# A change to a kernel

A Trainium2 kernel in raw Bass. Each change is traced through the code before it is run; then its result is given, and at the end why.

## The inputs

From the reference program:

~~~python
D_MODEL = 1024
BATCH = 1
SEQ = 1024
DEPTH = 2
GRID_W = 64
CTX_LEN = 256
N_MIXERS = 3
Q_BLOCK = 128
ROPE_THETA = 10000.0
NORM_EPS = 1e-6
GQA_HEAD_DIM = 128
GQA_HEADS = D_MODEL // GQA_HEAD_DIM
GQA_KV_HEADS = GQA_HEADS // 4
GQA_GROUP = GQA_HEADS // GQA_KV_HEADS
GQA_WIDTH = GQA_HEADS * GQA_HEAD_DIM
GQA_KV_WIDTH = GQA_KV_HEADS * GQA_HEAD_DIM
GQA_PROJ = 2 * GQA_WIDTH + 2 * GQA_KV_WIDTH
NA_HEAD_DIM = 64
NA_HEADS = D_MODEL // NA_HEAD_DIM
NA_WIDTH = NA_HEADS * NA_HEAD_DIM
NA_KH = 8
NA_KW = 16
NA_PROJ = 4 * NA_WIDTH
MLA_HEADS = 8
MLA_Q_LORA = 512
MLA_KV_LORA = 256
MLA_NOPE = 128
MLA_ROPE = 64
MLA_V = 128
MLA_WIDTH = MLA_HEADS * MLA_V
MLA_PROJ = MLA_Q_LORA + MLA_KV_LORA + MLA_ROPE + MLA_WIDTH
kernel_name = 'hybrid_gqa_natten_mla_prefix_dit'
_drawn_inputs = setup_inputs
def setup_inputs(seed: int = 0) -> dict:
    key = jax.random.key(seed)
    ks = jax.random.split(key, 24)
    f32 = jnp.float32
    D = D_MODEL
    n_a = len(range(0, DEPTH, N_MIXERS))
    n_b = len(range(1, DEPTH, N_MIXERS))
    n_c = len(range(2, DEPTH, N_MIXERS))
    def dense(k, shape):
        return jax.random.normal(k, shape, f32) * shape[-2] ** -0.5
    def gain(k, shape):
        return 1.0 + 0.05 * jax.random.normal(k, shape, f32)
    return {
        'x': jax.random.normal(ks[0], (BATCH, SEQ, D), f32),
        'c': jax.random.normal(ks[1], (BATCH, D), f32),
        'ctx': jax.random.normal(ks[2], (BATCH, CTX_LEN, D), f32),
        'c_ctx': jax.random.normal(ks[3], (D,), f32),
        'mod_w': 0.5 * dense(ks[4], (DEPTH, D, 3 * D)),
        'mod_b': 0.01 * jax.random.normal(ks[5], (DEPTH, 3 * D), f32),
        'norm_g': gain(ks[6], (DEPTH, D)),
        'final_g': gain(ks[7], (D,)),
        'ga_w_in': dense(ks[8], (n_a, D, GQA_PROJ)),
        'ga_q_g': gain(ks[9], (n_a, GQA_HEAD_DIM)),
        'ga_k_g': gain(ks[10], (n_a, GQA_HEAD_DIM)),
        'ga_w_out': dense(ks[11], (n_a, GQA_WIDTH, D)),
        'na_w_in': dense(ks[12], (n_b, D, NA_PROJ)),
        'na_rpb': 0.1 * jax.random.normal(ks[13], (n_b, NA_HEADS, 2 * NA_KH - 1, 2 * NA_KW - 1), f32),
        'na_w_out': dense(ks[14], (n_b, NA_WIDTH, D)),
        'mla_w_in': dense(ks[15], (n_c, D, MLA_PROJ)),
        'mla_q_g': gain(ks[16], (n_c, MLA_Q_LORA)),
        'mla_kv_g': gain(ks[17], (n_c, MLA_KV_LORA)),
        'mla_w_uq': dense(ks[18], (n_c, MLA_Q_LORA, MLA_HEADS * (MLA_NOPE + MLA_ROPE))),
        'mla_w_ukv': dense(ks[19], (n_c, MLA_KV_LORA, MLA_HEADS * (MLA_NOPE + MLA_V))),
        'mla_w_out': dense(ks[20], (n_c, MLA_WIDTH, D)),
    }
def setup_inputs(seed=0):
    import zlib
    import numpy as np
    out = dict(_drawn_inputs(seed))
    spreads = {}
    factors = {'ctx': 3.382, 'mod_b': 8.0, 'norm_g': 8.0, 'ga_q_g': 8.0, 'ga_k_g': 8.0, 'na_rpb': 8.0}
    for name, (base, spread) in spreads.items():
        noise = np.random.default_rng([zlib.crc32(name.encode()), seed]).standard_normal(out[name].shape)
        drawn = base * np.exp(spread * noise) if base else spread * noise
        out[name] = __import__('jax').numpy.asarray(drawn.astype(out[name].dtype))
    for name, factor in factors.items():
        out[name] = (out[name] * factor).astype(out[name].dtype)
    return out
~~~

## The kernel

This version passes the check below. Parts that the changes do not touch are left out, as marked.

~~~python
from contextlib import ExitStack, contextmanager
import numpy as np
import concourse.bass as bass
from concourse import mybir
ALU = mybir.AluOpType
ACT = mybir.ActivationFunctionType
F32 = mybir.dt.float32
F32R = mybir.dt.float32r
I32 = mybir.dt.int32
AX = mybir.AxisListType.X
P = 128
D = 1024
KT = D // P
NCTX, NLAT = 256, 1024
T = NCTX + NLAT
TT = T // P
# ... lines 17 to 19 left out
THETA = 10000.0
HD = 128
QH, KVH = 8, 2
GROUP = QH // KVH
NH, ND = 16, 64
# ... lines 25 to 29 left out
STRIPS, HALVES = 4, 2
# ... lines 31 to 38 left out
PAIRS = NH // 2
UNITS = STRIPS * PAIRS
STEPS = 4 * UNITS
ALL_CHUNKS = [(0, NCTX), (NCTX, 512), (NCTX + 512, 512)]
LAT_CHUNKS = [(NCTX, 512), (NCTX + 512, 512)]
def rope_tables():
    nf = HD // 4
    inv = (np.float32(THETA) ** (-np.arange(nf, dtype=np.float32) / np.float32(nf))).astype(np.float32)
# ... lines 47 to 66 left out
class Core:
# ... lines 68 to 70 left out
        self.free = []
        self.sems, self.old_sems = [], []
    def sb(self, name, shape, dt=F32):
        size = int(np.prod(shape[1:])) * 4
        size = (size + 63) // 64 * 64
        for r in self.free:
            if r[0] + size <= r[1]:
                at = r[0]
                r[0] += size
                return self.nc.alloc_sbuf_tensor_at(name, shape, dt, offset=at)
        raise ValueError(f"{name}: {size} bytes in {self.free}")
    def ps(self, name, shape):
        return self.stack.enter_context(self.nc.psum_tensor(name, shape, F32))
    def sem(self, name):
        self.sems.append(self.nc.alloc_semaphore(name=name))
        return self.sems[-1]
    @contextmanager
    def block(self):
        with self.nc.Block() as block:
            old = self.old_sems
# ... lines 91 to 95 left out
        for sem in old:
# ... lines 97 to 101 left out
        self.free = [[self.BASE + int(a * 1024), self.BASE + int(b * 1024)] for a, b in ranges]
# ... lines 103 to 105 left out
        self.stack, self.free = keep
    @contextmanager
    def place(self, *ranges):
        keep = self.free
        self.free = [[self.BASE + int(a * 1024), self.BASE + int(b * 1024)] for a, b in ranges]
        yield
        self.free = keep
class NormSteps:
    PARTS = [(0, NCTX, 1), (NCTX, NLAT, 0)]
    def __init__(self, c, consts, l, xt, hi, lo, mod, sums, t_, rb):
        self.consts, self.l, self.xt, self.hi, self.lo, self.mod, self.sums = consts, l, xt, hi, lo, mod, sums
        self.t_, self.rb = t_, rb
        self.root, self.inv = c.sb(f"root{l}", [P, TT]), c.sb(f"inv{l}", [P, TT])
        self.summed, self.rooted, self.recd, self.spread = (
            c.sem(f"{x}{l}") for x in ("summed", "rooted", "recip_done", "inv_spread"))
# ... lines 121 to 128 left out
    def spread_inverses(self, pe):
        pe.wait_ge(self.recd, 1)
        for t in range(TT):
            at = t * P + (512 - NCTX if t >= CT else 0)
            last = pe.transpose(self.rb[:, at // 512, at % 512:at % 512 + P],
                                self.inv[:, t:t + 1].broadcast_to([P, P]), self.consts["ident"][:, :])
        last.then_inc(self.spread, 1)
# ... lines 136 to 160 left out
class FirstWeights:
# ... lines 162 to 169 left out
    def split(self, pool, half):
        raw, hi, lo = (b[:, :, half * P:(half + 1) * P] for b in self.wbuf)
# ... lines 172 to 178 left out
        self.io, self.consts, self.mod, self.cols, self.banks = io, consts, mod, cols, banks
        self.row, self.w, self.halves = rows, bufs, halves
        self.loaded = [c.sem(f"wside_loaded{tag}_{i}") for i in range(len(bufs))]
        self.mm, self.rows, self.turned, self.colsd, self.gains = (c.sem(f"{x}{tag}") for x in (
            "side_mm", "side_rows", "side_turned", "side_cols", "side_gains"))
    def load(self, sp, g):
        half, n = g % 2, len(self.w)
# ... lines 186 to 188 left out
        at = j * D + b * 512
# ... lines 190 to 192 left out
        u, half, n = g // 2, g % 2, len(self.w)
# ... lines 194 to 216 left out
        at = KT * j + 4 * b
# ... lines 218 to 230 left out
        self.io, self.mod, self.cols, self.banks, self.sums = io, mod, cols, banks, sums
        self.w, self.halves, self.consts = bufs, halves, consts
# ... lines 233 to 239 left out
        at = j * D + b * 512
# ... lines 241 to 243 left out
        u, half = g // 2, g % 2
# ... lines 245 to 274 left out
        at = KT * j + 4 * b
# ... lines 276 to 286 left out
def norm_and_first_projections(c, io, consts, xt, hi, lo, mod, cols, first, wbuf, qk, kd, khi, klo, vhi, vlo, inv, q_split, w):
    nc = c.nc
    ident, ones, cs = consts["ident"], consts["ones"], consts["silu_cols"]
    raw, whi, wlo = wbuf
    NQK, N = QH + KVH, QH + KVH + KT
    G0, V0 = (QH + KVH + KVH) * HD, (QH + KVH) * HD
    RING = 6
    with c.scope(AREA_SCRATCH):
# ... lines 295 to 328 left out
        selector, rows = consts["selector"], work[:, 0, 0:512]
# ... lines 330 to 334 left out
        gains, rooted, recd = c.sem("gain_ready"), c.sem("qk_rooted"), c.sem("qk_recip")
# ... lines 336 to 348 left out
        with c.block() as block:
            @block.sync
            def _(sp):
# ... lines 352 to 374 left out
                def swap(m):
                    if m < QH:
                        sp.wait_ge(summed, m + 1)
                    else:
                        sp.wait_ge(normed, 3 * (m - QH + 1))
                    for b in range(4):
                        f = b ^ 1
                        sp.dma_start(work[32 * b:32 * b + 32, m % 2, 0:NLAT],
                                     head(m)[32 * f:32 * f + 32, NCTX:]).then_inc(swapped[m % 2], 16)
# ... lines 384 to 705 left out
        at = k0 + shift - c + GRID_W - 1
# ... lines 707 to 715 left out
GQA_N = len(GQA_TILES)
GQA_GROUPS = GQA_N // 2
S_RING = 5
# ... lines 719 to 740 left out
def grouped_attention(c, io, consts, qk, khi, klo, vhi, vlo, inv_qk, q_split, wa, w_out):
# ... lines 742 to 746 left out
    with c.scope(AREA_H, (170, 171)):
# ... lines 748 to 754 left out
        inv = c.sb("inv_sums", [P, 256])
        mx, sums = c.sb("mx", [P, 5, 3]), c.sb("sums", [P, GQA_N, 3])
        top = c.sb("mx_raw", [P, 5])
        nm, tot, rec = c.sb("nm", [P, 5]), c.sb("tot", [P, GQA_N]), c.sb("rec", [P, GQA_N])
        S, TB, O = c.ps("S", [P, S_RING, 512]), c.ps("TB", [P, 2, 512]), c.ps("O", [P, 512])
# ... lines 760 to 762 left out
        totd, recd, gated, invd = c.sem("g_total"), c.sem("g_recip"), c.sem("g_gated"), c.sem("g_inv")
        td, hid, lod = c.sem("g_turned"), c.sem("g_pt_hi"), c.sem("g_pt_lo")
        pvd, od, gl = c.sem("g_pv"), c.sem("g_out"), c.sem("g_gate_in")
# ... lines 766 to 789 left out
        with c.block() as block:
# ... lines 791 to 811 left out
            def _(pe):
# ... lines 813 to 832 left out
                def product(h, kv, gr, second, k):
# ... lines 834 to 846 left out
                    hi, lo = (cthi, ctlo) if q >= 8 else (pthi[:, (q // 2) % 2, :, :], ptlo[:, (q // 2) % 2, :, :])
# ... lines 848 to 869 left out
            def _(dve):
# ... lines 871 to 888 left out
                def low(h, p, k):
# ... lines 890 to 892 left out
                    hi, lo = pt(p)
# ... lines 894 to 969 left out
            def _(pool):
                def q_low(h, piece, no):
                    a, n = piece
                    pool.wait_ge(q_hi, h * 3 + no + 1)
                    pool.tensor_tensor(qlo[:, a:a + n], qk[:, bass.ds(h, 1), a:a + n].rearrange("p a n -> p (a n)"),
                                       qhi[:, a:a + n], ALU.subtract).then_inc(q_lo, 1)
                def gate(h, gr):
# ... lines 977 to 981 left out
                    pool.tensor_tensor(o, o, g[:, tok:tok + 256], ALU.mult).then_inc(gated, 1)
# ... lines 983 to 996 left out
                def split_weights(k):
# ... lines 998 to 1000 left out
                    pool.tensor_tensor(wa_lo[:, k, :], wa_raw[:, k, :], wa_hi[:, k, :], ALU.subtract).then_inc(wald, 1)
# ... lines 1002 to 1022 left out
    before = sum(4 if kind == "k" else 2 for kind, _ in PAIRS2[:j])
# ... lines 1024 to 1031 left out
def out_and_second_projections(c, io, consts, mod, qk, hi, lo, wa, w1, keys, bias0, w_out, w, w_out1):
    nc = c.nc
    ORDER = [*range(CT, TT), *range(CT)]
    N = TT
# ... lines 1036 to 1044 left out
    with c.scope((203, 203.5)):
        ss, root, inv = c.sb("x1_sums", [P, N]), c.sb("x1_root", [P, N]), c.sb("x1_inv", [P, N])
# ... lines 1047 to 1086 left out
    with c.scope():
        ps = c.ps("p2", [P, PSUM_BANKS, 512])
        wl, whd, wld = [c.sem(f"wo_loaded{k}") for k in range(4)], c.sem("wo_hi"), c.sem("wo_lo")
        ohd, old = c.sem("o_hi_done"), c.sem("o_lo_done")
# ... lines 1091 to 1111 left out
        vh, vl, vmm, voh, vout = (c.sem(x) for x in ("vw2_hi", "vw2_lo", "vmm2", "v2_hi", "v2_lo"))
# ... lines 1113 to 1168 left out
        with c.block() as block:
            @block.sync
            def _(sp):
# ... lines 1172 to 1206 left out
                def v_weights(i):
# ... lines 1208 to 1213 left out
                    else:
                        sp.wait_ge(vl, i - 1)
                    sp.dma_start(v_buffers(i)[0][:, :, :], w[:, 2 * D + 256 * i:2 * D + 256 * i + 256]
                                 .rearrange("(k p) n -> p k n", p=P)).then_inc(vld[i % 2], 16)
                def store(j, i, f=None):
                    kind, m = PAIRS2[j][0], PAIRS2[j][1] + i
                    item = item_of(j, i, f or 0)
                    slot = item % 3
                    if kind == "g":
                        sp.wait_ge(outg, max(gate_block(j, i, x) for x in range(2)) + 1)
                        sp.dma_start(io["gl"][m, :, :], gstage[:, PLACE[slot], 0:NLAT]).then_inc(stored[slot], 16)
# ... lines 1225 to 1229 left out
                    for low in range(2):
                        for a in range(2):
                            rows = slice(64 * low, 64 * low + 64)
# ... lines 1233 to 1235 left out
                            sp.dma_start(io["kq"][m, :, rows, at:at + 256].rearrange("s p n -> p s n"), from_).then_inc(stored[slot], 16)
# ... lines 1237 to 1253 left out
                def last_weights(k):
                    if k == 0:
# ... lines 1256 to 1259 left out
                        sp.wait_ge(vl, 1)
# ... lines 1261 to 1300 left out
                def first_inputs():
                    sp.wait_ge(vmm, 3 * TT)
                    sp.wait_ge(vl, 4)
# ... lines 1304 to 1325 left out
            def _(pe):
# ... lines 1327 to 1341 left out
                def step(n):
                    pe.wait_ge(old, n + 1)
# ... lines 1344 to 1435 left out
                for i in range(VB):
                    _, vwhi, vwlo = v_buffers(i)
                    pe.wait_ge(vl, i + 1)
# ... lines 1439 to 1458 left out
            def _(act):
                def o_high(n):
                    if n >= 2:
                        act.wait_ge(mm, n - 1)
                    act.copy(o_hi[:, n % 2, :, :], qk[:, :, tokens(n)]).then_inc(ohd, 1)
                def w_high(k):
                    act.wait_ge(wl[k], 16)
                    act.copy(wb_hi[:, k, :], wb_raw[:, k, :]).then_inc(whd, 1)
                def gate_row(s):
# ... lines 1468 to 1470 left out
                    act.copy(gate[:, :], ps[:, 6:8, :].rearrange("p a n -> p (a n)")).then_inc(gd, 1)
                def norm(n):
# ... lines 1473 to 1478 left out
                    act.activation(work(n), x_tile(n), ACT.Copy, scale=inv[:, n:n + 1]).then_inc(xnd, 1)
# ... lines 1480 to 1500 left out
                def cast(o):
# ... lines 1502 to 1512 left out
                    act.copy(whi[:, o % SLOTS, :, :], from_).then_inc(w2h, 1)
                def keep(j):
# ... lines 1515 to 1517 left out
                    act.copy(part1[:, :], bank(j, 0)).then_inc(kept, 1)
                def high(j, i, f):
                    kind = PAIRS2[j][0]
                    from_, slot = block_source(j, i, f), item_of(j, i, f) % 3
                    act.wait_ge(stored[slot], stored_by(item_of(j, i, f)))
# ... lines 1523 to 1530 left out
                    if kind == "q":
                        act.activation(placed(stage[:, PLACE[slot], 0:NLAT], f), strips(from_), ACT.Copy, scale=ND ** -0.5).then_inc(outh, 1)
                    elif kind == "g":
                        act.activation(placed(gstage[:, PLACE[slot], 0:NLAT], f), strips(from_), ACT.Silu).then_inc(outg, 1)
# ... lines 1535 to 1539 left out
                def high_ctx(j, i):
# ... lines 1541 to 1544 left out
                    act.copy(cstage[:, 0, :], ps[:, 6 + i, 0:NCTX]).then_inc(cth, 1)
                def v_high(i):
# ... lines 1547 to 1551 left out
                    act.copy(v_buffers(i)[1][:, :, :], v_buffers(i)[0][:, :, :]).then_inc(vh, 1)
                act.wait_ge(t1s, 3)
                act.copy(t1_hi[:, :, :], t1_raw[:, :, :]).then_inc(t1h, 1)
                for j, r, name in OP_OF:
# ... lines 1556 to 1579 left out
                    if o == 2:
                        act.wait_ge(t2s, 2)
                        act.copy(t2_hi[:, :, :], t2_raw[:, :, :]).then_inc(t2h, 1)
                    if o == 4:
                        act.wait_ge(t4s, 2)
                        act.copy(t4_hi[:, :, :], t4_raw[:, :, :]).then_inc(t4h, 1)
                    if o == 7:
                        act.wait_ge(t3s, 2)
                        act.copy(t3_hi, t3_raw).then_inc(t3h, 1)
# ... lines 1589 to 1591 left out
                for u in range(VB * TT):
# ... lines 1593 to 1595 left out
                    if u == 3:
                        act.wait_ge(g1t, 1)
                        act.copy(gate1[:, :], ps[:, 4:6, :].rearrange("p a n -> p (a n)")).then_inc(g1d, 1)
# ... lines 1599 to 1604 left out
            def _(dve):
                def o_low(n):
                    dve.wait_ge(ohd, n + 1)
                    dve.tensor_tensor(o_lo[:, :, tokens(n)], qk[:, :, tokens(n)], o_hi[:, n % 2, :, :],
                                      ALU.subtract).then_inc(old, 1)
                def w_low(k):
                    dve.wait_ge(whd, k + 1)
                    dve.tensor_tensor(wb_lo[:, k, :], wb_raw[:, k, :], wb_hi[:, k, :], ALU.subtract).then_inc(wld, 1)
# ... lines 1613 to 1623 left out
                def reciprocal(n):
                    dve.wait_ge(rtd, n + 1)
                    dve.reciprocal(inv[:, n:n + 1], root[:, n:n + 1]).then_inc(rcd, 1)
                def low(n):
                    dve.wait_ge(hid, n + 1)
                    dve.tensor_tensor(lo[:, :, tokens(n)], scaled[:, :, :], hi[:, :, tokens(n)], ALU.subtract).then_inc(lod, 1)
# ... lines 1630 to 1640 left out
                def t1_sum():
                    dve.wait_ge(lod, N - CT)
                    dve.tensor_tensor(t1_raw[:, :, :], part_of_h(hi, 0, 1), part_of_h(hi, 0, 0), ALU.subtract).then_inc(t1s, 1)
                    dve.wait_ge(t1s, 1)
                    dve.tensor_tensor(t1_raw[:, :, :], t1_raw[:, :, :], part_of_h(lo, 0, 1), ALU.add).then_inc(t1s, 1)
                    dve.wait_ge(t1s, 2)
                    dve.tensor_tensor(t1_raw[:, :, :], t1_raw[:, :, :], part_of_h(lo, 0, 0), ALU.subtract).then_inc(t1s, 1)
                    dve.wait_ge(t1s, 3)
                def t2_sum():
# ... lines 1650 to 1652 left out
                    dve.tensor_tensor(t2_raw[:, :, :], part_of_h(hi, 1, 1), t1_raw[:, :, :], ALU.subtract).then_inc(t2s, 1)
                    dve.wait_ge(t2s, 1)
                    dve.tensor_tensor(t2_raw[:, :, :], t2_raw[:, :, :], part_of_h(lo, 1, 1), ALU.add).then_inc(t2s, 1)
                    dve.wait_ge(t2s, 2)
                def t4_sum():
                    dve.tensor_tensor(t4_raw[:, :, :], part_of_h(hi, 1, 0), t2_raw[:, :, :], ALU.subtract).then_inc(t4s, 1)
                    dve.wait_ge(t4s, 1)
                    dve.tensor_tensor(t4_raw[:, :, :], t4_raw[:, :, :], part_of_h(lo, 1, 0), ALU.add).then_inc(t4s, 1)
                def t3_sum():
                    dve.wait_ge(spilled, 32)
                    dve.wait_ge(mm2, 7)
                    dve.tensor_tensor(t3_raw, t2_raw[:, :, :], part_of_h(hi, 0, 0), ALU.subtract).then_inc(t3s, 1)
                    dve.wait_ge(t3s, 1)
                    dve.tensor_tensor(t3_raw, t3_raw, part_of_h(lo, 0, 0), ALU.subtract).then_inc(t3s, 1)
                    dve.wait_ge(t3s, 2)
                def t_low(to, raw, high, highs, lows):
                    dve.wait_ge(highs, 1)
                    dve.tensor_tensor(to, raw, high, ALU.subtract).then_inc(lows, 1)
                def w_low2(o):
# ... lines 1672 to 1678 left out
                    dve.tensor_tensor(wlo[:, o % SLOTS, :, :], from_, whi[:, o % SLOTS, :, :], ALU.subtract).then_inc(w2l, 1)
# ... lines 1680 to 1708 left out
                def block_low(j, i, f):
# ... lines 1710 to 1712 left out
                    slot, from_ = item_of(j, i, f) % 3, block_source(j, i, f)
                    dve.wait_ge(outh, split_block(j, i, f) + 1)
                    high_, low_ = stage[:, PLACE[slot], 0:NLAT], stage[:, PLACE[slot], NLAT:2 * NLAT]
                    for s in range(STRIPS):
                        if kind == "q":
                            last = dve.scalar_tensor_tensor(
                                out=placed(low_, f)[:, s], in0=strips(from_)[:, s], scalar=ND ** -0.5,
                                in1=placed(high_, f)[:, s], op0=ALU.mult, op1=ALU.subtract)
                        else:
                            to, minus = (x[:, 256 * s:256 * s + 256].rearrange("p (r w) -> p r w", w=KEY_W)
                                         for x in (low_, high_))
                            last = dve.tensor_tensor(to, strip_keys(from_, s), minus, ALU.subtract)
                    last.then_inc(outl, 1)
                def low_ctx(j, i):
                    dve.wait_ge(cth, 2 * keys_before(j) + i + 1)
                    dve.tensor_tensor(cstage[:, 1, :], ps[:, 6 + i, 0:NCTX], cstage[:, 0, :], ALU.subtract).then_inc(ctl, 1)
                def v_low(i):
# ... lines 1730 to 1733 left out
                    dve.tensor_tensor(vwlo[:, :, :], vr[:, :, :], vwhi[:, :, :], ALU.subtract).then_inc(vl, 1)
# ... lines 1735 to 1786 left out
                for u in range(VB * TT):
# ... lines 1788 to 1792 left out
                    dve.tensor_tensor(to[:, :, 1:3, :], ps[:, V_RING[u % len(V_RING)], 0:256]
                                      .rearrange("p (a y z) -> p a y z", a=2, y=2), to[:, :, 0:4:3, :],
                                      ALU.subtract).then_inc(vout, 1)
            @block.gpsimd
            def _(pool):
# ... lines 1798 to 1802 left out
                def split(n):
# ... lines 1804 to 1809 left out
                    pool.tensor_tensor(to[1], from_, to[0], ALU.subtract).then_inc(firstl, 1)
                    pool.wait_ge(firstl, n + 1)
                def combine(o):
# ... lines 1813 to 1821 left out
                    if name == "S2":
                        pool.tensor_tensor(to, before, operand(j, "A11"), ALU.subtract).then_inc(summed, 1)
                    if name == "S3":
                        pool.tensor_tensor(to, operand(j, "A11"), operand(j, "A21"), ALU.subtract).then_inc(summed, 1)
                    if name == "S4":
                        pool.tensor_tensor(to, operand(j, "A12"), operand(j, "A22"), ALU.subtract).then_inc(halfsum, 1)
# ... lines 1828 to 1838 left out
                for k in range(KT):
                    pool.wait_ge(w1l[k], 16)
                    pool.tensor_tensor(w1_raw[:, k, :], w1_raw[:, k, :], gate1[:, :], ALU.mult).then_inc(w1g, 1)
# ... lines 1842 to 1844 left out
                    pool.tensor_tensor(w1_lo[:, k, :], w1_raw[:, k, :], w1_hi[:, k, :], ALU.subtract).then_inc(w1d, 1)
# ... lines 1846 to 1848 left out
KQ = 2 * STRIP_KEYS + 4 * 256
KQ_IN = 2 * STRIP_KEYS + 2 * 256
def neighbourhood_and_out(c, io, consts, keys, bias0, w_hi, w_lo):
    nc = c.nc
    with c.scope((0, 80), (112, 134.5)):
        kc = keys[:, 0:NH * NCTX].rearrange("p (h n) -> p h n", h=NH)
        kq = keys[:, NH * NCTX:].rearrange("p (s n) -> p s n", s=2)
        with c.place((112, 134.5)):
            g = c.sb("gate_in1", [P, 3, 256])
            bias = [bias0, *(c.sb(f"bias_set{i}", [P, HALVES, NKEYS]) for i in (1, 2))]
            prob = c.sb("nprob", [P, 3, NKEYS])
            inv, o = (c.sb(f"n_{x}", [P, 256]) for x in ("inv", "o"))
        vs = c.sb("v_strip", [P, 2, 6, 256], F32R)
        pthi, ptlo = c.sb("npt_hi", [P, 2, 12, P], F32R), c.sb("npt_lo", [P, 2, 12, P], F32R)
        ohi, olo = c.sb("on_hi", [P, 2, PAIRS, 256], F32R), c.sb("on_lo", [P, 2, PAIRS, 256], F32R)
        half = consts["silu_pad"][:, :, :].rearrange("p k n -> p (k n)")
        x, work, gain = c.sb("x_strip", [P, D]), c.sb("x_work", [P, D]), c.sb("final_gain", [P, D])
        nm, sums, rec, ss, mean, rinv, newton = (consts["selector"][:, 8 * i:8 * i + 8] for i in range(7))
    with c.scope():
        S, TB = c.ps("nS", [P, 2, 512]), c.ps("nTB", [P, 2, 512])
        O, acc = c.ps("nO", [P, 2, 512]), c.ps("nacc", [P, 2, 512])
        turnd = c.sem("q_swapped")
        gl, zero = c.sem("gain_in"), c.sem("bias_zeroed")
        qkl, vl = [c.sem(f"qk_in{i}") for i in range(2)], [c.sem(f"v_in{i}") for i in range(2)]
        bl = [c.sem(f"bias_in{i}") for i in range(3)]
        qkd, mxd, expd, recd, td, hid, lod = (c.sem(x_) for x_ in (
            "n_scores", "n_max", "n_exp", "n_recip", "n_turned", "n_pt_hi", "n_pt_lo"))
        pvd, halfd, invd, sumd, gid, od, ohd, old = (c.sem(x_) for x_ in (
            "n_pv", "n_half", "n_inv", "n_summed", "n_gate_inv", "n_gated", "n_o_hi", "n_o_lo"))
# ... lines 1878 to 1888 stand in the diff
        SETS = 3
        def S_(a, n):
            return S[:, :, :].rearrange("p b n -> p (b n)")[:, a:a + n]
        def place(p):
            u = p // 4
            return u // PAIRS, u % PAIRS, (p // 2) % 2, p % 2, u % 2
        def key_pieces(p):
            _, i, a, f, slot = place(p)
            own = NH * NCTX + KQ * slot + STRIP_KEYS * a + P * f
# ... lines 1898 to 1901 left out
        def rows(a):
            return slice(64 * a, 64 * a + 64)
# ... lines 1904 to 1914 left out
        END = STEPS + 32 + O1 + 4
        with c.block() as block:
            @block.sync
            def _(sp):
                def bias_in(gr):
                    s, i, a, _, _ = place(2 * gr)
# ... lines 1921 to 1923 left out
                def kq_in(u):
                    s, i, slot = u // PAIRS, u % PAIRS, u % 2
                    if u >= 2:
                        sp.wait_ge(qkd, 4 * (u - 2) + 4)
                    sp.dma_start(kq[:, slot, 0:KQ_IN].bitcast(F32), io["kq"][i, s]).then_inc(qkl[slot], 16)
                def vg_in(u):
                    s, i, slot = u // PAIRS, u % PAIRS, u % 2
                    if u >= 2:
                        sp.wait_ge(pvd, 2 * (u - 2) + 2)
                    for r in range(4):
                        sp.dma_start(vs[KEY_W * r:KEY_W * r + KEY_W, slot, 0:4, :].bitcast(F32),
# ... lines 1935 to 1941 stand in the diff
                bias_in(1)
                for u in range(UNITS):
                    if u + 1 < UNITS:
                        kq_in(u + 1)
                        bias_in(2 * u + 2)
                    vg_in(u)
                    if u + 1 < UNITS:
                        bias_in(2 * u + 3)
                    if u == PAIRS + 2:
                        sp.dma_start(gain[:, :], io["final_g"].rearrange("(a d) -> a d", a=1).broadcast_to([P, D])).then_inc(gl, 16)
            @block.tensor
            def _(pe):
                def scores(p):
                    s, i, a, f, slot = place(p)
                    if p % 4 == 0 and p:
                        pe.wait_ge(qkl[slot], 16 * (p // 8 + 1))
# ... lines 1958 to 1961 left out
                    q1, q2 = kq[:, slot, at:at + P], kq[:, slot, at + 512:at + 512 + P]
# ... lines 1963 to 1966 left out
                def turn(p, k):
                    _, _, _, f, _ = place(p)
                    b0, n, _ = turns(f, k)
                    if k == 0:
                        pe.wait_ge(expd, p + 1)
                    if p:
                        pe.wait_ge(lod, 2 * (p - 1) + k + 1)
                    for b in range(n):
# ... lines 1975 to 1993 stand in the diff
                    work_ = [[(4, 4, 0, 256), (5, 5, 0, 256), (1, 1, 0, 256)],
                             [(2, 2, 0, 256), (0, 0, 0, P), (3, 3, P, P)]][second]
                    for n, (j, v, at, width) in enumerate(work_):
                        stat = vs[:, slot, v, a * P:(a + 1) * P]
                        first, final = not second and n == 0, second and n == 2
                        pe.matmul(to[:, at:at + width], stat, hi[:, 256 * j + at:256 * j + at + width], start=first, stop=False)
                        last = pe.matmul(to[:, at:at + width], stat, lo[:, 256 * j + at:256 * j + at + width], start=False, stop=final)
                    if second:
                        last.then_inc(pvd, 1)
                def out_project(tile, b, k):
                    s, f = tile // 2, tile % 2
                    if f == 0 and b == 0:
                        pe.wait_ge(old, PAIRS * s + k + 1)
# ... lines 2007 to 2009 left out
                    h, l = (o_[:, s % 2, k, f * P:(f + 1) * P] for o_ in (ohi, olo))
                    pe.matmul(acc[:, b, :], h, w_hi[:, k, cols], start=(k == 0), stop=False)
                    pe.matmul(acc[:, b, :], h, w_lo[:, k, cols], start=False, stop=False)
                    last = pe.matmul(acc[:, b, :], l, w_hi[:, k, cols], start=False, stop=(k == PAIRS - 1))
                    last.then_inc(om, 1)
                for p in range(END):
                    q = p - LAG
                    if p < STEPS:
                        scores(p)
                    if 0 <= q < STEPS:
                        turn(q, 0)
                        turn(q, 1)
                    gr = (p - PV + 1) // 2
                    if 0 <= gr < STEPS // 2:
                        product(gr, (p - PV + 1) % 2 == 1)
# ... lines 2025 to 2027 left out
            def _(act):
# ... lines 2029 to 2033 left out
                def high(p, k):
                    _, _, _, f, _ = place(p)
                    _, n, j = turns(f, k)
                    act.wait_ge(td, 2 * p + k + 1)
                    if k == 0 and f == 0 and p // 2 >= 2:
                        act.wait_ge(pvd, p // 2 - 1)
                    act.copy(pthi[:, p // 2 % 2, j:j + 2 * n - 1:2, :],
                             TB[:, k, 0:n * P].rearrange("p (b q) -> p b q", q=P)).then_inc(hid, 1)
                def fold(gr):
# ... lines 2043 to 2051 stand in the diff
                        act.wait_ge(st, 16 * tile)
                    act.activation(work[:, :], x_of(tile), ACT.Square, scale=D ** -0.5,
                                   accum_out=ss[:, tile:tile + 1]).then_inc(sqd, 1)
                    if tile >= LATE:
                        act.wait_ge(sqd, tile + 1)
                        act.activation(mean[:, tile:tile + 1], ss[:, tile:tile + 1], ACT.Sqrt,
                                       bias=consts["eps"][:, :]).then_inc(late, 1)
                def x_in(tile):
                    if tile >= TILES - 2:
                        act.wait_ge(mxd, STEPS - 4 + 2 * (tile - TILES + 2))
# ... lines 2062 to 2072 left out
                for p in range(END):
                    q = p - LAG
                    if p == 4 * PAIRS + 2:
                        x_in(0)
                    if 0 <= p - 1 < STEPS:
                        exps(p - 1)
                    if 0 <= q < STEPS:
                        high(q, 0)
# ... lines 2081 to 2086 stand in the diff
                    for later in (4, 6):
                        done = o_step(p - later)
                        if not (done and done[1] == 1 and done[2] == PAIRS - 1 and (later == 4) == (done[0] >= LATE)):
                            continue
                        x_out(done[0])
                        if done[0] + 1 < TILES - 2:
                            x_in(done[0] + 1)
                    if p == STEPS + 1:
                        act.activation(mean[:, TILES - 1:TILES], consts["eps"][:, :], ACT.Sqrt).then_inc(switched, 1)
                        act.wait_ge(switched, 1)
                    if p in (STEPS - 2, STEPS):
                        x_in(TILES - 2 + (p - STEPS + 2) // 2)
# ... lines 2099 to 2102 left out
            def _(dve):
                def biggest(p):
                    _, _, _, f, _ = place(p)
# ... lines 2106 to 2111 left out
                    dve.wait_ge(qkd, p + 1)
                    if p >= 3:
                        dve.wait_ge(td, 2 * (p - 3) + 2)
                    dve.tensor_tensor_reduce(out=prob[:, p % 3, :], in0=S_(512 - NCTX, NKEYS), in1=bias[gr % SETS][:, f, :],
                                             scale=-1.0, scalar=3e38, op0=ALU.add, op1=ALU.min,
                                             accum_out=nm[:, p % 4:p % 4 + 1]).then_inc(mxd, 1)
                def reciprocal(p):
                    dve.wait_ge(expd, p + 1)
                    dve.reciprocal(rec[:, p % 8:p % 8 + 1], sums[:, p % 8:p % 8 + 1]).then_inc(recd, 1)
                def low(p, k):
                    _, _, _, f, _ = place(p)
                    _, n, j = turns(f, k)
                    dve.wait_ge(hid, 2 * p + k + 1)
                    to = slice(j, j + 2 * n - 1, 2)
                    dve.tensor_tensor(ptlo[:, p // 2 % 2, to, :], TB[:, k, 0:n * P].rearrange("p (b q) -> p b q", q=P),
                                      pthi[:, p // 2 % 2, to, :], ALU.subtract).then_inc(lod, 1)
                def unite(gr):
                    _, _, a, _, _ = place(2 * gr)
                    dve.wait_ge(halfd, gr + 1)
                    dve.tensor_tensor(half[rows(a), :], O[rows(a), gr % 2, 0:256], half[rows(a), :], ALU.add).then_inc(sumd, 1)
                def residual(tile, b):
                    dve.wait_ge(om, 16 * tile + 8 * b + 8)
# ... lines 2134 to 2147 left out
                def finish(tile):
                    if tile < LATE:
                        dve.wait_ge(rootd, tile + 1)
                    else:
                        dve.wait_ge(late, tile - LATE + 1)
                        dve.reciprocal(rinv[:, tile:tile + 1], mean[:, tile:tile + 1]).then_inc(lated, 1)
                        dve.wait_ge(lated, tile - LATE + 1)
                    for b in range(2):
                        cols = slice(512 * b, 512 * b + 512)
                        dve.scalar_tensor_tensor(out=work[:, cols], in0=x_of(tile)[:, cols], scalar=rinv[:, tile:tile + 1],
                                                 in1=gain[:, cols], op0=ALU.mult, op1=ALU.mult).then_inc(outd, 1)
                for p in range(END):
                    q = p - LAG
                    if p < STEPS:
                        biggest(p)
                    if p > OUT and (p - OUT) % 2 == 1 and (p - OUT) // 2 < STEPS // 2:
                        unite((p - OUT) // 2)
                    if 0 <= q < STEPS:
                        low(q, 0)
                        low(q, 1)
                    if 0 <= p - 1 < STEPS:
                        reciprocal(p - 1)
                    done = o_step(p - 1)
                    if done and done[2] == PAIRS - 1:
                        residual(done[0], done[1])
                    done = o_step(p - 3)
                    if done and done[1] == 1 and done[2] == PAIRS - 1:
# ... lines 2175 to 2179 left out
                    if done and done[1] == 1 and done[2] == PAIRS - 1 and done[0] < LATE:
                        if done[0] == 0:
                            dve.wait_ge(gl, 16)
                        finish(done[0])
            @block.gpsimd
            def _(pool):
                for i in range(1, SETS):
                    pool.memset(bias[i][:, :, 0:NCTX], 0.0).then_inc(zero, 1)
                def root(tile):
                    m, y, t = (x_[:, tile:tile + 1] for x_ in (mean, rinv, newton))
                    pool.wait_ge(rtd, tile + 1)
                    pool.tensor_scalar(y, y, SEED, None, ALU.mult).then_inc(rcd, 1)
                    for n in range(3):
                        at = 12 * tile + 4 * n + 1
                        pool.wait_ge(rcd, at)
                        pool.tensor_tensor(t, y, y, ALU.mult).then_inc(rcd, 1)
                        pool.wait_ge(rcd, at + 1)
                        pool.tensor_tensor(t, t, m, ALU.mult).then_inc(rcd, 1)
                        pool.wait_ge(rcd, at + 2)
                        pool.tensor_scalar(t, t, -0.5, 1.5, op0=ALU.mult, op1=ALU.add).then_inc(rcd, 1)
                        pool.wait_ge(rcd, at + 3)
                        pool.tensor_tensor(y, y, t, ALU.mult).then_inc(rootd if n == 2 else rcd, 1)
                def swap(u):
                    if u >= UNITS:
                        return
                    slot = u % 2
                    pool.wait_ge(qkl[slot], 16 * (u // 2 + 1))
                    for x in range(2):
                        pool.tensor_copy(kq[64 * x:64 * x + 64, slot, KQ_IN:],
                                         kq[64 - 64 * x:128 - 64 * x, slot, 2 * STRIP_KEYS:KQ_IN]).then_inc(turnd, 1)
# ... lines 2210 to 2244 stand in the diff
        with c.scope(AREA_CONST):
            consts = {"ident": c.sb("ident", [P, P]), "ones": c.sb("ones", [P, 1]), "eps": c.sb("eps", [P, 1]),
                      "silu_cols": c.sb("silu_cols", [P, 16]), "silu_pad": c.sb("silu_pad", [P, KT, 32]),
                      "lane_sum": c.sb("lane_sum", [P, 2]), "selector": c.sb("selector", [P, 63])}
            mod, cols = c.sb("mod", [P, 2, 24, 2]), c.sb("cols", [P, 66])
            inv = c.sb("qk_inv", [P, QH + KVH, TT])
# ... lines 2251 to 2254 left out
        io["bias_table"] = scratch("bias_scratch", [NH, KINDS, P, HALVES, LOCAL])
        io["gd"] = scratch("gate_scratch", [KT, P, T])
        io["kq"] = scratch("kq_scratch", [PAIRS, STRIPS, P, KQ_IN])
        io["kc"] = scratch("k_ctx_scratch", [PAIRS, P, 2, NCTX])
        io["vd"] = scratch("v_scratch", [PAIRS, 4, GRID_W, 4, 4 * ND])
        io["vc"] = scratch("v_ctx_scratch", [PAIRS, P, CT, 4 * ND])
        io["gl"] = scratch("gate1_scratch", [KT, P, NLAT])
        io["b12"] = scratch("b12_scratch", [2, P, 4, 512])
        with c.scope(AREA_H):
            hi, lo = c.sb("h_hi", [P, KT, T], F32R), c.sb("h_lo", [P, KT, T], F32R)
# ... lines 2265 to 2282 left out
        with c.scope((134.5, 139.5)):
            bias0 = c.sb("bias_set0", [P, HALVES, NKEYS])
        ga, na, ga_out, na_out = io["ga_w_in"], io["na_w_in"], io["ga_w_out"], io["na_w_out"]
        steps = [
            lambda: norm_and_first_projections(c, io, consts, xt, hi, lo, mod, cols, FirstWeights(c, "q0", ga, 0, wbuf),
                                               wbuf, qk, kd, khi, klo, vhi, vlo, inv, q_split, ga),
            lambda: grouped_attention(c, io, consts, qk, khi, klo, vhi, vlo, inv, q_split, wa, ga_out),
            lambda: out_and_second_projections(c, io, consts, mod, qk, hi, lo, wa, w1, keys, bias0, ga_out, na, na_out),
# ... lines 2291 to 2308 left out
    io, in_map = {}, {}
# ... lines 2310 to 2313 left out
        io[name] = nc.dram_tensor(f"in_{name}", a.shape, _mybir.dt.from_np(a.dtype), kind="ExternalInput").ap()
# ... lines 2315 to 2318 left out
~~~

## The check

Each version is built for the chip and then run in the instruction-level simulator with its race detector on. The run must end, and the outputs must be finite and agree with the reference within bounds. A version can fail by a data race, a semaphore race, a deadlock, NaN or inf, wrong values, a read of memory that it has not written, or a refusal by the build. The simulator fills memory that was never written with NaN and refuses most reads of bytes that still belong to an earlier tile.

## Change 1, to the kernel above

~~~diff
--- before.py
+++ after.py
@@ -1878,11 +1878,12 @@
         om, xl, x2d, sqd, rtd, rcd, outd, st = (c.sem(x_) for x_ in (
             "l_mm", "x1_in", "x2_half", "x2_squared", "x2_seeded", "x2_newton", "x_out", "x_stored"))
         meand, rootd, late, switched = c.sem("x2_mean"), c.sem("x2_root_done"), c.sem("x2_late_root"), c.sem("root_table_in")
-        lated = c.sem("x2_late_recip")
+        lated, invt = c.sem("x2_late_recip"), c.sem("n_inv_turned")
         x_last, st_last = [c.sem(f"x1_last_in{b}") for b in range(2)], [c.sem(f"x_last_stored{b}") for b in range(2)]
         LAG = 2
         PV = LAG + 3
         OUT = PV + 1
+        INV = PV + 2
         O1 = 4
         TILES = STRIPS * HALVES
         LATE = TILES - 3
@@ -1935,7 +1936,7 @@
                                      io["vd"][i, r, FIRST_COL[s]:FIRST_COL[s] + KEY_W]).then_inc(vl[slot], 16)
                     sp.dma_start(vs[:, slot, 4:6, :].bitcast(F32), io["vc"][i]).then_inc(vl[slot], 16)
                     if u >= 3:
-                        sp.wait_ge(gid, 2 * (u - 3) + 2)
+                        sp.wait_ge(gid, u - 2)
                     sp.dma_start(g[:, u % 3, :], io["gl"][i, :, s * 256:s * 256 + 256]).then_inc(vl[slot], 16)
                 sp.sem_inc(qkl[0], 16)
                 sp.sem_inc(bl[0], 16)
@@ -1975,19 +1976,24 @@
                         last = pe.transpose(TB[:, k, b * P:(b + 1) * P], prob[:, p % 3, (b0 + b) * P:(b0 + b + 1) * P],
                                             consts["ident"][:, :])
                     last.then_inc(td, 1)
+                def spread_inverses(u):
+                    pe.wait_ge(recd, 4 * u + 4)
+                    if u:
+                        pe.wait_ge(invd, u)
+                    for f in range(HALVES):
+                        at = 4 * (u % 2)
+                        both = rec[:, at:at + 4].rearrange("p (a f) -> p a f", a=2)[:, :, f:f + 1].broadcast_to([P, 2, 64])
+                        last = pe.transpose(O[:, 1, 256 + f * P:256 + (f + 1) * P], both, consts["ident"][:, :])
+                    last.then_inc(invt, 1)
                 def product(gr, second):
                     _, _, a, _, slot = place(2 * gr)
                     hi, lo = (t[:, gr % 2, :, :].rearrange("p j q -> p (j q)") for t in (pthi, ptlo))
                     to = O[:, gr % 2, 0:256]
                     if not second:
-                        pe.wait_ge(recd, 2 * gr + 2)
                         if gr >= 2:
                             pe.wait_ge(sumd, gr - 1)
-                            pe.wait_ge(invd, gr - 1)
-                        for r in range(2):
-                            at = (2 * gr + r) % 8
-                            pe.transpose(O[:, gr % 2, 256 + r * P:256 + (r + 1) * P],
-                                         rec[:, at:at + 1].broadcast_to([P, P]), consts["ident"][:, :])
+                        if a == 1:
+                            spread_inverses(gr // 2)
                         pe.wait_ge(lod, 4 * gr + 4)
                         if gr % 2 == 0:
                             pe.wait_ge(vl[slot], 96 * (gr // 4 + 1))
@@ -2043,9 +2049,13 @@
                     _, _, a, _, _ = place(2 * gr)
                     act.wait_ge(pvd, gr + 1)
                     if gr >= 2:
-                        act.wait_ge(od, gr - 1)
-                    act.copy(inv[rows(a), :], O[rows(a), gr % 2, 256:512]).then_inc(invd, 1)
+                        act.wait_ge(od, gr // 2)
                     act.copy(half[rows(a), :], O[rows(1 - a), gr % 2, 0:256]).then_inc(halfd, 1)
+                def take_inverses(u):
+                    act.wait_ge(invt, u + 1)
+                    if u:
+                        act.wait_ge(od, u)
+                    act.copy(inv[:, :], O[:, 1, 256:512]).then_inc(invd, 1)
                 def norm(tile):
                     act.wait_ge(x2d, 2 * tile + 2)
                     if tile:
@@ -2081,6 +2091,8 @@
                         high(q, 1)
                     if p >= OUT and (p - OUT) % 2 == 0 and (p - OUT) // 2 < STEPS // 2:
                         fold((p - OUT) // 2)
+                    if p >= INV and (p - INV) % 4 == 0 and (p - INV) // 4 < UNITS:
+                        take_inverses((p - INV) // 4)
                     done = o_step(p - 2)
                     if done and done[1] == 1 and done[2] == PAIRS - 1:
                         norm(done[0])
@@ -2210,35 +2222,27 @@
                         pool.wait_ge(turnd, 2 * (u - 1) + x + 1)
                 pool.wait_ge(zero, SETS - 1)
                 swap(1)
-                for gr in range(STEPS // 2):
-                    s, i, a, _, slot = place(2 * gr)
-                    if a == 0:
-                        if gr:
-                            pool.wait_ge(old, gr // 2)
-                        swap(gr // 2 + 2)
-                    if gr >= 24 and gr % 8 == 0:
-                        root(gr // 8 - 3)
-                    pool.wait_ge(invd, gr + 1)
-                    if a == 0:
-                        pool.wait_ge(vl[slot], 96 * (gr // 4 + 1))
-                    if gr >= 2:
-                        pool.wait_ge(od, gr - 1)
-                    pool.tensor_tensor(inv[rows(a), :], inv[rows(a), :], g[rows(a), gr // 2 % 3, :], ALU.mult).then_inc(gid, 1)
-                    pool.wait_ge(gid, gr + 1)
-                    pool.wait_ge(sumd, gr + 1)
-                    if a == 0 and gr >= 2:
-                        pool.wait_ge(old, gr // 2)
-                    pool.tensor_tensor(o[rows(a), :], half[rows(a), :], inv[rows(a), :], ALU.mult).then_inc(od, 1)
-                    if a == 1:
-                        u = gr // 2
-                        pool.wait_ge(od, gr + 1)
-                        if s >= 2:
-                            pool.wait_ge(om, 32 * (s - 2) + 32)
-                        hi, lo = (o_[:, s % 2, i, :].rearrange("p (h r c) -> p r h c", h=2, c=8) for o_ in (ohi, olo))
-                        raw = o[:, :].rearrange("p (r h c) -> p r h c", h=2, c=8)
-                        pool.tensor_copy(hi, raw).then_inc(ohd, 1)
-                        pool.wait_ge(ohd, u + 1)
-                        pool.tensor_tensor(lo, raw, hi, ALU.subtract).then_inc(old, 1)
+                for u in range(UNITS):
+                    s, i, slot = u // PAIRS, u % PAIRS, u % 2
+                    if u:
+                        pool.wait_ge(old, u)
+                    swap(u + 2)
+                    if u >= 12 and u % 4 == 0:
+                        root(u // 4 - 3)
+                    pool.wait_ge(invd, u + 1)
+                    pool.wait_ge(vl[slot], 96 * (u // 2 + 1))
+                    pool.tensor_tensor(inv[:, :], inv[:, :], g[:, u % 3, :], ALU.mult).then_inc(gid, 1)
+                    pool.wait_ge(gid, u + 1)
+                    pool.wait_ge(sumd, 2 * u + 2)
+                    pool.tensor_tensor(o[:, :], half[:, :], inv[:, :], ALU.mult).then_inc(od, 1)
+                    pool.wait_ge(od, u + 1)
+                    if s >= 2:
+                        pool.wait_ge(om, 32 * (s - 2) + 32)
+                    hi, lo = (o_[:, s % 2, i, :].rearrange("p (h r c) -> p r h c", h=2, c=8) for o_ in (ohi, olo))
+                    raw = o[:, :].rearrange("p (r h c) -> p r h c", h=2, c=8)
+                    pool.tensor_copy(hi, raw).then_inc(ohd, 1)
+                    pool.wait_ge(ohd, u + 1)
+                    pool.tensor_tensor(lo, raw, hi, ALU.subtract).then_inc(old, 1)
 def backbone(nc, io, stop=None):
     with ExitStack() as stack:
         c = Core(nc, stack)
~~~

### Trace

1. Hunks in order.
 - Setup: adds semaphore `invt` and `INV = PV + 2`, which is 7 (PV = 5, OUT = 6).
 - SP: the wait before loading `g[:, u % 3, :]` becomes `gid >= u - 2`.
 - PE: adds `spread_inverses(u)`, which reads `rec` and writes `O[:, 1, 256:512]`. It is called once per unit from `product(gr, False)` when `a == 1`. The per-group transposes and their waits on `recd` and `invd` go.
 - ACT: `fold` loses its copy into `inv` and waits `od >= gr // 2`. `take_inverses(u)` copies `O[:, 1, 256:512]` to all of `inv`, at p = 7 + 4u.
 - Pool: one pass per unit on whole `inv`, `o` and `half`. `gid` and `od` now count units.

2. Indices. `place(2*gr)` gives u = gr // 2 and a = gr % 2, so a == 1 means gr = 2u+1 and `to` lies in bank 1 of O. The old code put `rec[(2gr+r) % 8]` in rows(a), columns of r. For gr = 2u+a that is 4(u%2) + 2a + r. The new operand is `rec[:, at:at+4]` viewed as (a f), with f fixed and a spread over 64 columns each. Its transpose gives row 64a+x the value `rec[at + 2a + f]`. For u = 1: at = 4, f = 1, a = 1 gives slot 7, and the old code gave (2*3+1) % 8 = 7. The values agree. The operand is [P, 2, 64] with partitions from dim 0 and later steps along the row, the form the Trainium skill's SBUF page describes for an engine operand. It has 128 columns against 128 output columns. `rec` and `ident` are both fp32, as before.

3. Is `rec` complete and kept? `recd >= 4u+4` covers reciprocals of steps 4u to 4u+3. DVE issues the last of them in its trip 4u+4, and PE asks in trip 4u+6. The overwrite of slot 4(u%2) is reciprocal(4u+8), in DVE trip 4u+9. That trip has already run `low(4u+7, ...)`, which needs `hid`, then `td` from `turn(4u+7)`. PE issues that turn after the transposes of u, and PE completes in program order. The read comes before the overwrite.

4. Are the transposes into bank 1 safe against earlier users? For gr = 2u+1 with u >= 1, `sumd >= gr - 1 = 2u` means unite(2u-1) has finished with bank 1, and it followed that group's fold through `halfd`. `invd >= u` means take(u-1) has finished. For u = 0 nothing came before. The first product matmul with `start=True` comes later and clears bits, not the transposed data, so columns 256:512 survive, and columns 0:256 accumulate after the transposes. Values hold.

5. Does the ring of waits cycle? For u = 1:
 - fold(2) at ACT p = 10 waits `od >= 1`.
 - Unit 0 on Pool needs `invd >= 1` (ACT p = 7) and `sumd >= 2` (unite(1), DVE p = 9, after fold(1) at ACT p = 8).
 - take(1) at p = 11 waits `od >= 1` too.
 - PE's `invd >= 1` comes at p = 10, after take(0) at p = 7.

 For the last unit, 31, take is at p = 131, fold(63) at 132 and unite(63) at 133. END is 168, so all are reached. `old` for a unit still hangs on `sumd >= 2u+2`, as before, so the partly omitted `o_step` gets no later producer. No cycle appears.

6. Pool's buffers.
 - `inv` is overwritten by take(u) after `od >= u`, when the multiply of u-1 has read it.
 - `half` rows are overwritten by fold(2u) and fold(2u+1), both after `od >= u`.
 - `o` is rewritten after `wait_ge(old, u)` at the unit's top. That covers both conversions, because the low one waited on `ohd`.
 - The in-place product into `inv` is followed by `gid >= u+1`, and `o` by `od >= u+1`, which meets the GPSIMD page's warning about cores not being ordered.
 - `g` for unit u reuses the slot of u-3, whose read is the (u-2)th `gid`.
 - `vl` gets 6 * 16 = 96 per unit per slot, matching `96 * (u // 2 + 1)`.
 - `root` at gr = 24, 32, ... becomes u = 12, 16, ..., with the same arguments 0 to 4.

7. Which PE work shares bank 1 with `take_inverses`? The increment of `invt` sits on the last transpose inside `product(2u+1, False)`, before that product's matmuls. `to = O[:, 1, 0:256]` covers all partitions and the same bank. For ordinary u, PE issues the first half in trip 4 + 2(2u+1) = 4u+6 and the second half in trip 4u+7. ACT issues the take in trip 4u+7 too. Does anything else order the two?

8. Trip 7, u = 0. ACT first runs `high(5, 0)` and `high(5, 1)`, needing `td >= 12` from `turn(5, 1)`. PE issues that turn in trip 7, after the first half in trip 6, so the first half is complete. Then PE goes on to `product(1, True)`. Its body, printed from `pe.wait_ge(vl...)` on, waits only under `if not second`, so it starts its matmuls into bank 1 right after the turn. ACT, after its two copies, checks only `invt >= 1` and reads `O[:, 1, 256:512]`. Nothing makes ACT wait for `pvd >= 2`, and nothing makes PE wait for `invd >= 1` before those matmuls. The wait for `invd` on PE comes only in trip 10. The two are unordered.

9. Last unit, u = 31, p = 131. Here q = 129 is past STEPS = 128, so ACT runs no `high`. Its last tie is fold(62) at p = 130 on `pvd >= 63`, then `invt >= 32`. PE continues from the transposes straight into the first half's six matmuls, once `lod >= 256` holds, and then the second half. Even the first half is now unordered with the ACT read.

10. Do disjoint columns excuse it? The Trainium skill's PSUM page says a TensorE write and a ScalarE read in one bank × 32-partition quadrant collide even at disjoint columns, and that software must guard by bank. Both sides span all four quadrants. The old `fold` read `inv` columns only after `pvd >= gr + 1`, when the bank's matmuls were finished. That protection went with the moved copy. The bytes themselves do not overlap, so values in a byte-exact model would stay right; the fault is the bank conflict.

11. Other new neighbours. fold(2u) and unite(2u) use bank 0 while PE works in bank 1, and fold(2u+1) waits for `pvd >= 2u+2`. These hold.

12. Weighing. Index mapping, ring reuse, semaphore counts and progress all check out. The one failure found is the ACT read of bank 1 in `take_inverses` beside unsynchronised matmuls of `product(2u+1, ...)`, met first at trip 7 and again for each unit. The forecast is a PSUM bank race. The remaining doubt is whether the detector counts disjoint columns of one bank.

Verdict before the run: it fails with a data race (chance of passing: 27 in 100).

### Result

The version was refused by the build.

~~~text
AssertionError: matmul: the stationary operand (lhsT) lowers to [[63, 128], [2, 2], [0, 64]], which must be a [K, M] pattern with exactly one free dimension (got 3 dims including the partition dim); slice or rearrange lhsT so its free dims merge (the compiler back end: "RHS AP can only have one free dimension")
  line 1953, in neighbourhood_and_out: @block.tensor
  line 2030, in _: product(gr, (p - PV + 1) % 2 == 1)
  line 1996, in product: spread_inverses(gr // 2)
  line 1986, in spread_inverses: last = pe.transpose(O[:, 1, 256 + f * P:256 + (f + 1) * P], both, consts["ident"][:, :])
~~~

## Trying a fix

The message refuses the stationary operand of the transpose in `spread_inverses`: [[63, 128], [2, 2], [0, 64]]. The 63 is the row of `selector`, of which `rec` is a slice; [2, 2] is `a` in `"p (a f) -> p a f"`, and [0, 64] the broadcast. A jump of 2 after 64 repeats has no single stride, so the two free dimensions cannot merge. The change's `both = ...` line set it off; step 2 accepted it. Read straight from `rec`, each stationary operand here must repeat one column, so one 64-wide transpose per (f, a) writes `rows(a)`. Four full-width ones would need 512 columns where 256 are free in bank 1. No other printed transpose has this form. Step 7's fault also stands: `take_inverses` reads bank 1 beside the matmuls of `product(2u+1, ...)`. It needs the `pvd` wait that the old copy had.

~~~diff
--- before.py
+++ after.py
@@ -1982,7 +1982,8 @@
                         pe.wait_ge(invd, u)
                     for f in range(HALVES):
-                        at = 4 * (u % 2)
-                        both = rec[:, at:at + 4].rearrange("p (a f) -> p a f", a=2)[:, :, f:f + 1].broadcast_to([P, 2, 64])
-                        last = pe.transpose(O[:, 1, 256 + f * P:256 + (f + 1) * P], both, consts["ident"][:, :])
+                        for a in range(2):
+                            at = 4 * (u % 2) + 2 * a + f
+                            last = pe.transpose(O[rows(a), 1, 256 + f * P:256 + (f + 1) * P],
+                                                rec[:, at:at + 1].broadcast_to([P, 64]), consts["ident"][:, :])
                     last.then_inc(invt, 1)
                 def product(gr, second):
@@ -2054,4 +2055,5 @@
                 def take_inverses(u):
                     act.wait_ge(invt, u + 1)
+                    act.wait_ge(pvd, 2 * u + 2)
                     if u:
                         act.wait_ge(od, u)
~~~

Each operand now lowers to [[63, 128], [0, 64]], one free dimension, and the four outputs cover both row halves with the same slots as before. `pvd >= 2u+2` finishes bank 1's matmuls before the copy; those matmuls need only `high` up to step 4u+3, so no cycle arises, and `invd` still guards the next write. The risk is a 64-row output starting at partition 64, which the tile rules allow, and a hidden fault in left-out lines. Chance of passing: 80 in 100.

The patched version was refused by the build.

~~~text
DOES NOT COMPILE: (Matmult: I-15049)Source Kernel "kernel:"File "kernel.py",line 1986 [INTERNAL_ERROR] [NCC_IBIR151] PSUM partition on transpose matrix multiplication outputs must be 0, got partition 64 instead!
[cut]
~~~

### A second try, on top of the first

The first fault is gone: the strides no longer appear. The first try's patch fell short, because it placed outputs at `O[rows(1), ...]`. The new message, whose end is cut, refuses line 1986, the patched `pe.transpose`: a transpose's PSUM output must start at partition 0, and `rows(1)` is 64:128. The repair must fill rows 64:128 from slot `4 * (u % 2) + 2 + f` with an output that starts at 0. Taking a = 1 first over all 128 rows, then a = 0 over rows 0:64, leaves each half its value, since the later transpose overwrites, as the repeated ones into `TB` already do, and PE completes in issue order. The height is `64 * (a + 1)` in both operand and output. A plain matmul at partition 64 would multiply rather than move. The `pvd` wait stays.

~~~diff
--- before.py
+++ after.py
@@ -1982,8 +1982,8 @@
                         pe.wait_ge(invd, u)
                     for f in range(HALVES):
-                        for a in range(2):
+                        for a in (1, 0):
                             at = 4 * (u % 2) + 2 * a + f
-                            last = pe.transpose(O[rows(a), 1, 256 + f * P:256 + (f + 1) * P],
-                                                rec[:, at:at + 1].broadcast_to([P, 64]), consts["ident"][:, :])
+                            last = pe.transpose(O[0:64 * (a + 1), 1, 256 + f * P:256 + (f + 1) * P],
+                                                rec[:, at:at + 1].broadcast_to([P, 64 * (a + 1)]), consts["ident"][:, :])
                     last.then_inc(invt, 1)
                 def product(gr, second):
~~~

All four outputs now start at partition 0 and every operand has one free dimension, so both refusals are answered. Rows 0:64 end with a = 0 and rows 64:128 with a = 1 for each f; `invt` follows the last write. The remaining risks are the rewrite of rows 0:64 without a wait between two transposes, which queue order covers, and a race that no run has yet been able to show. Chance of passing: 84 in 100.

The patched version passed the check.

The run confirms that the build takes the operands and outputs and that values agree; nothing ran on a chip. The patch cures the refusals, but restores four transposes a unit. The merged copy into `inv` and the one Pool pass per unit stay. No version was built with the new transposes and without the `pvd` wait, so no run tests that wait alone. "which the tile rules allow": not for a transpose. "need only `high` up to step 4u+3": in every unit but the last, `turn(4u+5, 1)`, queued ahead of the second half, waits `lod >= 8u+10`, hence `high(4u+4, 1)`. ACT issues that copy in trip 4u+6, before the take in trip 4u+7, so it makes no cycle. The waits of `scores` other than the one on `qkl` are in left-out lines, and for them only the finished run speaks.

## Why change 1 failed

`pe.transpose` passes its data operand as the stationary operand. Two free dims merge only if the outer step equals the inner step times the inner count; 2 is not 0 * 64. The rule that lhsT must have exactly one free dimension comes from the build's first message. The old `rec[:, at:at + 1].broadcast_to([P, P])` had one free dim.

The second message gives another rule: a transpose's PSUM output starts at partition 0. The old transposes kept it by writing all 128 rows and letting `fold` pick `rows(a)`.

On a chip. The build refuses this version, so no program exists and nothing reaches a chip.

The trace in hindsight. Step 2 went wrong. It computed the row values correctly, then accepted the three-dim operand as legal from the SBUF page's account of partitions and row steps, and from 128 columns matching 128. That page describes engine operands in general, and a matmul's stationary side is narrower. Whether the pick and the repeat merge was never asked, so step 12 forecast a race where the build refused the version. The removed line with `broadcast_to([P, P])` and the stationary `vs[:, slot, v, a * P:(a + 1) * P]` each show one free dim, against two in the new operand.

Steps 7 to 10 named a second fault: `take_inverses` reading bank 1 beside the matmuls of `product(2u+1, ...)`. No run shows it, because the build stopped first and the first try already added the wait. By the printed waits it stands in the failing version. The patched version does not have it: the copy of `O[:, 1, 256:512]` comes after `pvd >= 2u+2`, and PE waits for `invd` before it writes that bank again.

To carry over. When a change gives a transpose or matmul a new stationary operand, write out its free steps and counts and check that they merge into one dimension. A strided pick followed by a step-0 repeat does not merge, even when the element count is right. For a transpose, check too that its PSUM output starts at partition 0.
